# A change to a kernel

A Trainium2 kernel in Tile for eight cores. Each change is traced through the code before it is run; then its result is given, and at the end why.

## The inputs

From the reference program:

~~~python
D_MODEL = 1024
BATCH = 1
SEQ = 1024
DEPTH = 2
DEC_BATCH = 1
DEC_SEQ = 256
PAST_LEN = 128
GRID_W = 64
HEAD_DIM = 64
N_Q_HEADS = 8
N_KV_HEADS = 2
Q_PER_KV = N_Q_HEADS // N_KV_HEADS
Q_WIDTH = N_Q_HEADS * HEAD_DIM
KV_WIDTH = N_KV_HEADS * HEAD_DIM
SG_GROUPS = 8
SG_GROUP_DIM = 64
SG_WIDTH = SG_GROUPS * SG_GROUP_DIM
CHUNK = 128
Q_BLOCK = 128
D_FF = 2048
CONV_W = 3
ROPE_THETA = 10000.0
EPS = 1e-6
IN_WIDTH = Q_WIDTH + 2 * KV_WIDTH + 2 * SG_WIDTH + 2 * D_MODEL
kernel_name = "hybrid_gqa_gmlp_convffn_encoder"
_drawn_inputs = setup_float32
def setup_float32(seed: int = 0) -> dict:
    key = jax.random.key(0)
    ks = jax.random.split(key, 20)
    f32 = jnp.float32
    def nrm(k, shape, fan_in):
        return jax.random.normal(k, shape, f32) * (fan_in ** -0.5)
    def gain(k, shape):
        return 1.0 + 0.02 * jax.random.normal(k, shape, f32)
    return {
        "x_prompt": jax.random.normal(ks[0], (BATCH, SEQ, D_MODEL), f32),
        "x_sample": jax.random.normal(ks[1], (DEC_BATCH, DEC_SEQ, D_MODEL), f32),
        "attn_norm_g": gain(ks[2], (DEPTH, D_MODEL)),
        "w_in": nrm(ks[3], (DEPTH, D_MODEL, IN_WIDTH), D_MODEL),
        "q_norm_g": gain(ks[4], (DEPTH, HEAD_DIM)),
        "k_norm_g": gain(ks[5], (DEPTH, HEAD_DIM)),
        "sg_norm_g": gain(ks[6], (DEPTH, SG_WIDTH)),
        "sg_w": nrm(ks[7], (DEPTH, SG_GROUPS, CHUNK, CHUNK), CHUNK),
        "sg_b": gain(ks[8], (DEPTH, SG_GROUPS, CHUNK)),
        "w_branch_a": nrm(ks[9], (DEPTH, Q_WIDTH, D_MODEL), Q_WIDTH),
        "w_branch_b": nrm(ks[10], (DEPTH, SG_WIDTH, D_MODEL), SG_WIDTH),
        "w_mix_out": nrm(ks[11], (DEPTH, D_MODEL, D_MODEL), D_MODEL),
        "ffn_norm_g": gain(ks[12], (DEPTH, D_MODEL)),
        "w_up": nrm(ks[13], (DEPTH, D_MODEL, 2 * D_FF), D_MODEL),
        "conv_w": nrm(ks[14], (DEPTH, CONV_W, 2 * D_FF), CONV_W),
        "conv_b": 0.02 * jax.random.normal(ks[15], (DEPTH, 2 * D_FF), f32),
        "w_down": nrm(ks[16], (DEPTH, D_FF, D_MODEL), D_FF),
        "final_norm_g": gain(ks[17], (D_MODEL,)),
    }
def setup_float32(seed=0):
    import zlib
    import numpy as np
    out = dict(_drawn_inputs(seed))
    spreads = {}
    factors = {'attn_norm_g': 2.934,
     'q_norm_g': 8.0,
     'k_norm_g': 8.0,
     'sg_norm_g': 5.447,
     'sg_b': 5.84,
     'ffn_norm_g': 2.788,
     'conv_b': 2.707,
     'final_norm_g': 2.871}
    for name, (base, spread) in spreads.items():
        noise = np.random.default_rng([zlib.crc32(name.encode()), seed]).standard_normal(out[name].shape)
        drawn = base * np.exp(spread * noise) if base else spread * noise
        out[name] = __import__('jax').numpy.asarray(drawn.astype(out[name].dtype))
    for name, factor in factors.items():
        out[name] = (out[name] * factor).astype(out[name].dtype)
    return out
def setup_inputs():
    return {k: jnp.asarray(v).astype(jnp.bfloat16) for k, v in setup_float32(0).items()}
~~~

## The kernel

This version passes the check below. Parts that the changes do not touch are left out, as marked.

~~~python
import ml_dtypes
import numpy as np
import concourse.bass as bass
from concourse import mybir
from concourse.kernels.custom_comms.mesh import tile_mesh_allgather_device
BF = mybir.dt.bfloat16
F16 = mybir.dt.float16
F32 = mybir.dt.float32
I32 = mybir.dt.int32
ACT = mybir.ActivationFunctionType
ALU = mybir.AluOpType
AX = mybir.AxisListType
GROUPS = [list(range(8))]
CORES = ("core_a", "core_b", "hbm")
C = 160
EPS = 1e-6
JA = 12
def input_shard_spec():
    return {
        "x_prompt": (None, CORES, None),
        "x_sample": (None, CORES, None),
    }
def rope_tables():
# ... lines 24 to 26 left out
    for r in range(8):
# ... lines 28 to 30 left out
        for d in range(64):
            pos = row if d < 32 else col
            ang = pos * freq[d % 16]
            sign = -1.0 if (d % 32) < 16 else 1.0
            for g in range(2):
                out[r, g * 64 + d, 0] = np.cos(ang)
                out[r, g * 64 + d, 1] = sign * np.sin(ang)
    return out
def swap_index(m):
    return m - m % 32 + (m % 32 + 16) % 32
def kernel(tc, ins, outs):
    nc = tc.nc
# ... lines 43 to 54 left out
    with (
        tc.sbuf_pool(name="wp", bufs=12) as wp,
        tc.sbuf_pool(name="cp", bufs=1) as cp,
        tc.sbuf_pool(name="ap", bufs=1) as ap,
# ... lines 59 to 62 left out
        tc.tile_pool(name="dp", bufs=1, space=bass.MemoryType.DRAM) as dp,
    ):
        mm = nc.tensor.matmul
        sync_dep = mybir.DependencyInfo(mybir.DependencyClass.Sync, mybir.DependencyReason.DATA)
        wq = []
        def wload(dst, src):
            i = nc.sync.dma_start(dst, src).ins
            if len(wq) >= 3:
                tc.add_manual_dep(i, wq[-3].name, sync_dep, reason="weight queue depth")
            wq.append(i)
        def W(src):
            t = wp.tile([128, src.shape[1], src.shape[2]], BF, tag="w", name="w")
            k = src.shape[1]
            n = 2 if k * src.shape[2] > 2048 else 1
            for a in range(n):
                sl = slice(a * k // n, (a + 1) * k // n)
                wload(t[:, sl], src[:, sl])
            return t
        def pa_(name, shape=None, dt=F32):
            return pA.tile(shape or [128, 512], dt, tag="a", name=name)
        def ps_(name, shape=None):
            return pS.tile(shape or [128, 512], F32, tag="s", name=name)
        def pt_(name, shape, dt=F32):
            return pT.tile(shape, dt, tag="t", name=name)
        xp = ap.tile([128, 1024], BF, tag="y", name="xp")
        xs = ap.tile([32, 1024], BF, tag="ys", name="xs")
        nc.sync.dma_start(xp[:], ins["x_prompt"][0])
        nc.sync.dma_start(xs[:], ins["x_sample"][0])
        cst = cp.tile([128, 512], BF, name="cst")
        nc.scalar.dma_start(cst[:], consts_d[:])
        pra = cp.tile([16, 128], BF, name="pra")
        nc.scalar.dma_start(pra[:], ins["attn_norm_g"].rearrange("l (t p) -> (l t) p", p=128))
        onesd = cp.tile([128, 128], BF, name="onesd")
        nc.gpsimd.memset(onesd[:], 1.0 / 1024)
        epst = cp.tile([128, 1], F32, name="epst")
        nc.gpsimd.memset(epst[:], EPS)
        pr = ap.tile([128, 3, 128], BF, tag="sends", name="pr", bufs=2)
        nc.gpsimd.memset(pr[:], 0.0)
        for r0, nm in ((0, "q_norm_g"), (2, "k_norm_g")):
# ... lines 102 to 106 left out
        rope = ap.tile([128, 2, C], F32, tag="uT", name="rope", bufs=2)
# ... lines 108 to 114 left out
        sgw = ap.tile([128, 2, 8, 128], BF, tag="fT", name="sgw")
        sgg = cp.tile([128, 2, 512], BF, name="sgg")
        sgb = cp.tile([2, 2, 4, 128], BF, name="sgb")
        def sg_loads():
            for l in range(2):
                nc.sync.dma_start(sgg[:, l], ins["sg_norm_g"][l : l + 1, :].to_broadcast([128, 512]))
                nc.sync.dma_start(sgw[:, l], ins["sg_w"][l].rearrange("g (a b) q -> (g a) b q", a=16))
                nc.sync.dma_start(sgb[:, l], ins["sg_b"][l].rearrange("(i h) p -> h i p", h=2))
        identb = cst[:, 0:128]
        permb = cst[:, 128:256]
        blk = cst[:, 256:384]
        sel = cst[0:2, 384:512]
        permh = cp.tile([128, 128], F16, name="permh")
        nones = cp.tile([128, 128], BF, name="nones")
        nc.gpsimd.memset(nones[:], -1.0)
        mpads = []
        for i in range(2):
            mp = cp.tile([128, 128], BF, name=f"mpad{i}")
            nc.gpsimd.memset(mp[:], 0.0)
            mpads.append(mp)
        nc.scalar.preload_act_table_set("natural_log_exp_and_others")
        x = cp.tile([128, 8, C], F32, name="x")
        oT = cp.tile([128, 4, C], BF, name="oT")
        ybT = cp.tile([128, 4, C], BF, name="ybT")
        recv = {}
        for l in range(2):
            for pc, nj in ((0, JA), (1, 16 - JA)):
                rv = cp.tile([128, 10, 8 * nj], F16, name=f"recv{l}{pc}")
# ... lines 143 to 147 left out
        ga = cp.tile([128, 16], F32, name="ga")
        par = cp.tile([128, 3, 128], F32, name="par")
        parb = cp.tile([128, 4], BF, name="parb")
        gsw = cp.tile([128, 4], F32, name="gsw")
        parf = par[:].rearrange("p a b -> p (a b)")
        ropes = {}
        def g_attn(l, t):
            return ga[:, l * 8 + t : l * 8 + t + 1]
        def g_ffn(l, t):
            return parf[:, 16 + l * 8 + t : 17 + l * 8 + t]
        def g_fin(t):
            return parf[:, 32 + t : 33 + t]
        def c_b(l, t):
            return parf[:, 64 + l * 32 + t : 65 + l * 32 + t]
        def c_w(l, w, t):
            i = 128 + l * 96 + w * 32 + t
            return parf[:, i : i + 1]
        def par_setup_a():
            ptp = pt_("ptp", [128, 128], BF)
            nc.tensor.transpose(ptp[:], pr[:, 0, :], identb)
            nc.vector.tensor_copy(par[:, 0, :], ptp[:])
            nc.vector.tensor_copy(parb[:], par[:, 0, 0:4])
        def par_setup_b():
            pg = pt_("pg", [128, 4])
            mm(pg[:], permb, parb[:], start=True, stop=True)
            nc.vector.tensor_copy(gsw[:], pg[:])
            for l in range(2):
                for nm, o in (("k", 2), ("q", 0)):
                    tb = cp.tile([128, 2, C], F32, name=f"rope_{nm}{l}")
                    eng = nc.vector if l == 0 and nm == "k" else nc.gpsimd
                    eng.tensor_scalar(tb[:, 0, :], rope[:, 0, :], par[:, 0, o + l : o + l + 1], None, ALU.mult)
                    eng.tensor_scalar(tb[:, 1, :], rope[:, 1, :], gsw[:, o + l : o + l + 1], None, ALU.mult)
                    ropes[nm, l] = tb
        def par_setup_c():
            ptp = pt_("ptpc", [128, 2, 128], BF)
            for i in range(2):
                nc.tensor.transpose(ptp[:, i, :], pr[:, 1 + i, :], identb)
            nc.vector.tensor_copy(par[:, 1:3, :], ptp[:])
        sgT = cp.tile([128, 2, 8, 128], BF, name="sgT")
        sgTs = cp.tile([128, 2, 8, 32], BF, name="sgTs")
        sgbs = cp.tile([2, 2, 4, 32], BF, name="sgbs")
        def sg_setup(l):
            ptg = pt_("ptg", [128, 8, 128], BF)
            for b in range(8):
                nc.tensor.transpose(ptg[:, b, :], sgw[:, l, b, :], identb)
            nc.vector.tensor_copy(
                sgT[:, l].rearrange("q g (a b) -> q b g a", b=8),
                ptg[:].rearrange("q b (g a) -> q b g a", g=8),
            )
            nc.vector.tensor_copy(sgTs[:, l], sgT[:, l, :, bass.ds(soff, 32)])
            nc.vector.tensor_copy(sgbs[:, l], sgb[:, l, :, bass.ds(soff, 32)])
        def rstd_from(ps, out):
            nc.scalar.activation(out, ps, ACT.Ln, bias=epst[:])
            nc.scalar.activation(out, out, ACT.Exp, scale=-0.5)
        class Norm:
            def __init__(self):
                self.ps = pt_("psn", [128, C])
                self.sq = tp.tile([128, 8, C], BF, tag="sq", name="sq", bufs=1)
            def square(self, t):
                nc.scalar.activation(self.sq[:, t, :], x[:, t, :], ACT.Square)
            def add(self, t, start=None, stop=None):
                mm(self.ps[:], onesd[:], self.sq[:, t, :], start=t == 0 if start is None else start, stop=t == 7 if stop is None else stop)
            def rstd(self):
                rs = tp.tile([128, C], F32, tag="rs", name="rs", bufs=1)
                rstd_from(self.ps[:], rs[:])
                return rs
        def scaled(gain, rs, tag, dt):
            hh = ap.tile([128, 8, C], dt, tag=tag, name=tag)
            for t in range(8):
                nc.vector.scalar_tensor_tensor(hh[:, t, :], x[:, t, :], gain(t), rs[:], ALU.mult, ALU.mult)
            return hh
        def newton(ss, n, out, scale):
            m = tp.tile([128, 4], F32, tag="nw", name="nw")
            a, b = m[0:n, 0:1], m[0:n, 1:2]
            y = out
            nc.vector.tensor_scalar(a, ss, scale, EPS, ALU.mult, ALU.add)
            nc.vector.tensor_scalar(y.bitcast(I32), a.bitcast(I32), -0.5, float(0x5F3759DF), ALU.mult, ALU.add)
            for _ in range(2):
                nc.vector.tensor_tensor(b, y, y, ALU.mult)
                nc.vector.scalar_tensor_tensor(b, b, -0.5, a, ALU.mult, ALU.mult)
                nc.vector.scalar_tensor_tensor(y, b, 1.5, y, ALU.add, ALU.mult)
        def layer(l, norm):
            w_in = ins["w_in"][l].rearrange("(t p) c -> p t c", p=128)
            w_kv = W(w_in[:, :, 512:768])
            w_u = W(w_in[:, :, 768:1280])
            w_q = W(w_in[:, :, 0:512])
            w_vs = W(w_in[:, :, 1280:1792])
# ... lines 235 to 238 left out
            w_a = wp.tile([128, 4, 1024], BF, tag="w", name="w")
# ... lines 240 to 244 left out
            mixd = ins["w_mix_out"][l].rearrange("(t p) c -> p t c", p=128)
            w_m = [W(mixd[:, 4 * i : 4 * i + 4, :]) for i in range(2)]
            upd = ins["w_up"][l].rearrange("(t p) c -> p t c", p=128)
            dnd = ins["w_down"][l].rearrange("(t p) c -> p t c", p=128)
            w_ug, w_uv = [], []
            for i in range(4):
                w_ug.append(W(upd[:, :, 512 * i : 512 * i + 512]))
                w_uv.append(W(upd[:, :, 2048 + 512 * i : 2560 + 512 * i]))
            w_dn = [W(dnd[:, 4 * i : 4 * i + 4, :]) for i in range(4)]
            rs = norm.rstd()
            h = scaled(lambda t: g_attn(l, t), rs, "h", F16)
            def colT(w, ct, k=8, src=None, name="ps", out=None):
                if out is None:
                    out = pa_(name)[:, 0:C]
                src = h if src is None else src
                for t in range(k):
                    mm(out, w[:, t, ct : ct + 128], src[:, t, :], start=t == 0, stop=t == k - 1)
                return out
            send = ap.tile([128, C + 130], F16, tag="send", name="send", bufs=2)
            sends = ap.tile([32, 642], BF, tag="sends", name="sends", bufs=2)
            kv = ap.tile([128, 8, C + 130], F16, tag="kv", name="kv", bufs=2)
            sendv = send[:, C : C + 130].rearrange("p (g d) -> p g d", g=2)
            sendsv = sends[:, 512:642].rearrange("p (g d) -> p g d", g=2)
            nc.gpsimd.memset(sendv[:, :, 64:65], 1.0)
            nc.gpsimd.memset(sendsv[:, :, 64:65], 1.0)
            psk, psv = pa_("psk"), pa_("psv")
            u3 = ps_("u3", [128, 3, C])
            for t in range(8):
                mm(psk[:, 0:C], w_kv[:, t, 0:128], h[:, t, :], start=t == 0, stop=t == 7)
                mm(psv[:, 0:128], h[:, t, 0:128], w_kv[:, t, 128:256], start=t == 0, stop=t == 7)
                for i in range(3):
                    mm(u3[:, i, :], w_u[:, t, i * 128 : i * 128 + 128], h[:, t, :], start=t == 0 and i == 0, stop=t == 7, skip_group_check=True)
            sqk = tp.tile([128, C], BF, tag="sqk", name="sqk", bufs=1)
            kraw = tp.tile([128, C], F16, tag="kraw", name="kraw", bufs=1)
            nc.scalar.activation(sqk[:], psk[:, 0:C], ACT.Square)
            nc.vector.tensor_copy(kraw[:], psk[:, 0:C])
            nc.scalar.copy(sendv[:, :, 0:64], psv[:, 0:128].rearrange("p (g d) -> p g d", g=2))
            def q_mms(b):
                q2 = ps_("q2", [128, 2, C])
                for ii in range(2):
                    i = 2 * b + ii
                    for t in range(8):
                        for e in range(2):
                            mm(
                                q2[e * 64 : e * 64 + 64, ii, :],
                                w_q[:, t, e * 256 + i * 64 : e * 256 + i * 64 + 64],
# ... lines 291 to 304 left out
            rk = tp.tile([128, C], F32, tag="rk", name="rk", bufs=1)
            rstd_from(psm[:], rk[:])
            t1 = tp.tile([128, C], F32, tag="t1k", name="t1", bufs=1)
            t2 = tp.tile([128, C], F32, tag="t2k", name="t2", bufs=1)
# ... lines 309 to 315 left out
            qT = ap.tile([128, 4, C], F16, tag="qT", name="qT", bufs=2)
            def q_norm(b):
                q2v = q2s[b][:].rearrange("p a b -> p (a b)")
                sqq = tp.tile([128, 2 * C], BF, tag="sqq", name="sqq")
                nc.scalar.activation(sqq[:], q2v, ACT.Square)
                pm2 = pa_("pm2", [128, 2 * C])
                mm(pm2[:], blk, sqq[:], start=True, stop=True)
                rq = tp.tile([128, 2 * C], F32, tag="rq", name="rq")
                rstd_from(pm2[:], rq[:])
                qn = tp.tile([128, 2, C], F16, tag="qn", name="qn")
                nc.vector.tensor_tensor(qn[:].rearrange("p a b -> p (a b)"), q2v, rq[:], ALU.mult)
                return qn
            def q_rope(b, qn):
                pw2 = pa_("pw2", [128, 2, C])
                mm(pw2[:], permh[:], qn[:], start=True, stop=True)
                t1 = tp.tile([128, 2, C], F32, tag="t1", name="t1q", bufs=1)
                t2 = tp.tile([128, 2, C], F32, tag="t2", name="t2q", bufs=1)
                cb = ropes["q", l][:, 0:1, :].to_broadcast([128, 2, C])
                sb2 = ropes["q", l][:, 1:2, :].to_broadcast([128, 2, C])
                nc.gpsimd.tensor_tensor(t1[:], qn[:], cb, ALU.mult)
                nc.vector.tensor_tensor(t2[:], pw2[:], sb2, ALU.mult)
                nc.vector.tensor_tensor(qT[:, 2 * b : 2 * b + 2, :], t1[:], t2[:], ALU.add)
# ... lines 338 to 343 left out
            uT = ap.tile([128, 4, C], BF, tag="uT", name="uT", bufs=2)
            def vs_mms(c0, n):
                ps = pa_("psvn")
                for t in range(8):
                    mm(ps[0:n, :], h[:, t, c0 : c0 + n], w_vs[:, t, :], start=t == 0, stop=t == 7)
                return ps
            def vs_norm(ps, n, dst):
                vg = tp.tile([128, 512], F32, tag="vg", name="vg")
                tc.keep_in_program_order(nc.scalar.activation(vg[0:n], ps[0:n], ACT.Gelu_apprx_tanh))
                jk = tp.tile([128, 512], BF, tag="jk", name="jk", bufs=1)
                ss = tp.tile([128, 2], F32, tag="ss", name="ss")
                nc.scalar.activation(jk[0:n], vg[0:n], ACT.Square, accum_out=ss[0:n, 0:1])
                newton(ss[0:n, 0:1], n, ss[0:n, 1:2], 1.0 / 512)
                nc.vector.scalar_tensor_tensor(dst, vg[0:n], ss[0:n, 1:2], sgg[0:n, l], ALU.mult, ALU.mult)
            vsn = ap.tile([128, 512], BF, tag="vsn", name="vsn", bufs=2)
            pvs = vs_mms(128, 32)
            q_rope(0, qn0)
            vs_norm(pvs, 32, sends[:, 0:512])
            gath = dp.tile([256, 642], BF, name=f"gath{l}")
            tile_mesh_allgather_device(tc, gath[:], sends[:], "R p f -> S (R p) f", replica_groups=GROUPS)
            pvs = vs_mms(0, 128)
            q_rope(1, qn1)
            vs_norm(pvs, 128, vsn[:])
            vss = ap.tile([128, 512], BF, tag="vss", name="vss", bufs=2)
            v_s = ap.tile([128, 2, 130], BF, tag="v_s", name="v_s", bufs=2)
            nc.gpsimd.dma_start(v_s[:], gath[:, 512:642].rearrange("(a p) c -> p a c", p=128))
            nc.gpsimd.dma_start(vss[:], gath[bass.ds((pid_g // 4) * 128, 128), 0:512])
            tc.keep_in_program_order(nc.scalar.activation(uT[:, 0:3, :], u3[:], ACT.Gelu_apprx_tanh))
            ps = colT(w_u, 384)
            nc.scalar.activation(uT[:, 3, :], ps, ACT.Gelu_apprx_tanh)
            tg = ap.tile([128, 16, C], BF, tag="tg", name="tg")
            def gates(j0, n):
                pg = pa_("psg", [128, 3, C])
                for j in range(n):
                    colT(w_g[(j0 + j) // 4], ((j0 + j) % 4) * 128, out=pg[:, j, :])
                nc.scalar.activation(tg[:, j0 : j0 + n, :], pg[:, 0:n, :], ACT.Tanh, scale=0.5)
            def spatial(vsrc, wsg, bias, c0, n):
                ps = pa_("pssp", [128, 4, n])
                mm(ps[:], sel, bias, start=True, stop=False, skip_group_check=True)
                for i in range(4):
                    for hf in range(2):
                        g = 2 * i + hf
                        mm(ps[hf * 64 : hf * 64 + 64, i, :], vsrc[:, g * 64 : g * 64 + 64], wsg[:, g, :], start=False, stop=True, skip_group_check=True)
                nc.vector.tensor_tensor(ybT[:, :, c0 : c0 + n], ps[:], uT[:, :, c0 : c0 + n], ALU.mult)
            ks = ap.tile([128, 256], F16, tag="ks", name="ks")
            nc.gpsimd.tensor_copy(ks[:].rearrange("p (r c) -> p r c", r=8), kv[:, :, 128:160])
            qs = ap.tile([128, 128], F16, tag="qs", name="qs")
            nc.gpsimd.tensor_copy(qs[:].rearrange("p (i c) -> p i c", i=4), qT[:, :, 128:160])
            half = [slice(0, 64), slice(64, 128)]
            class Unit:
                def __init__(self, n, i):
                    self.n, self.i = n, i
                    self.q = qs if i is None else qT[:, i, 0:128]
                    self.nk = 2 if i is None else 8
                    self.nb = 1 if i is None else 2
                    self.mxp = tp.tile([128, 2, 2], F32, tag="mxp", name="mxp")
                def scores(self, bs):
                    for b in bs:
                        for e in range(2):
                            S = ps_("S")
                            if self.i is None:
                                mm(S[:, 0:256], qs[half[e], :], ks[half[e], :], start=True, stop=True)
                                nc.vector.tensor_reduce(self.mxp[:, e, 0:1], S[:, 0:256], AX.X, ALU.max)
                            else:
                                mm(S[:], self.q[half[e], :], kv[half[e], 4 * b : 4 * b + 4, 0:128], start=True, stop=True)
                                nc.vector.tensor_reduce(self.mxp[:, e, b : b + 1], S[:], AX.X, ALU.max)
                def rowmax(self):
                    mp = mpads[self.n % 2]
                    nc.vector.tensor_reduce(mp[:, 0:128:64], self.mxp[:, :, 0 : self.nb], AX.X, ALU.max)
                    pm = pt_("pmt", [128, 128], BF)
                    nc.tensor.transpose(pm[:], mp[:], identb)
                    self.mrow = tp.tile([128, 128], BF, tag="mrow", name="mrow")
                    nc.scalar.copy(self.mrow[:], pm[:])
                    self.PT = tp.tile([128, 2, 8, 128], BF, tag="PT", name="PT")
                def probs(self, b):
                    nk = min(4, self.nk)
                    STs = [pa_("ST", [128, nk, 128]) for _ in range(2)]
                    for e in range(2):
                        mm(STs[e][:], nones[half[e], :], self.mrow[half[e], :].unsqueeze(1).to_broadcast([64, nk, 128]), start=True, stop=False, skip_group_check=True)
                    for k in range(nk):
                        for e in range(2):
                            kk = ks[half[e], k * 128 : k * 128 + 128] if self.i is None else kv[half[e], 4 * b + k, 0:128]
                            mm(STs[e][:, k, :], kk, self.q[half[e], :], start=False, stop=True, skip_group_check=True)
                    for e in range(2):
                        nc.scalar.activation(self.PT[:, e, 4 * b : 4 * b + nk, :], STs[e][:], ACT.Exp, scale=0.125)
                def values(self):
                    self.av = pt_("av", [128, 2, 65])
                    for b in range(self.nb):
                        for e in range(2):
                            for kt in range(4 * b, min(4 * b + 4, self.nk)):
                                v = v_s[:, kt, e * 65 : e * 65 + 65] if self.i is None else kv[:, kt, C + e * 65 : C + e * 65 + 65]
                                mm(self.av[:, e, :], self.PT[:, e, kt, :], v, start=kt == 0 and e == 0, stop=kt == self.nk - 1, skip_group_check=True)
                    rc = tp.tile([128, 2], F32, tag="rc", name="rc")
                    nc.vector.reciprocal(rc[:], self.av[:, :, 64])
                    self.on = tp.tile([128, 2, 64], BF, tag="on", name="on")
                    nc.vector.tensor_tensor(self.on[:], self.av[:, :, 0:64], rc[:].unsqueeze(2).to_broadcast([128, 2, 64]), ALU.mult)
                def out(self):
                    po = pt_("po", [128, 128], BF)
                    nc.tensor.transpose(po[:], self.on[:].rearrange("p a b -> p (a b)"), identb)
                    if self.i is None:
                        nc.scalar.copy(oT[:, :, 128:160], po[:].rearrange("p (a b) -> p a b", a=4))
                    else:
                        nc.scalar.copy(oT[:, self.i, 0:128], po[:])
            mT = ap.tile([128, 8, C], BF, tag="mT", name="mT")
            mb = ap.tile([128, 8, C], F32, tag="fT", name="mb")
            def branch_b(t):
                pb = colT(w_b, t * 128, k=4, src=ybT, name="pb")
                nc.vector.scalar_tensor_tensor(mb[:, t, :], tg[:, t, :], 1.0, pb, ALU.add, ALU.mult)
# ... lines 452 to 491 left out
            units[4].out()
            tc.keep_in_program_order(nc.scalar.preload_act_table_set("natural_log_exp_and_others"))
            for t in range(8):
                pa = colT(w_a, t * 128, k=4, src=oT, name="pa")
                ma = tp.tile([128, C], F32, tag="ma", name="ma")
                nc.vector.scalar_tensor_tensor(ma[:], tg[:, 8 + t, :], 1.0, pa, ALU.add, ALU.mult)
                eng = nc.vector if t % 2 else nc.gpsimd
                eng.tensor_tensor(mT[:, t, :], ma[:], mb[:, t, :], ALU.add)
            norm = Norm()
            px = {}
            def mix(o, ks_):
                for t in ks_:
                    mm(px[o][:, 0:C], w_m[t // 4][:, t % 4, o * 128 : o * 128 + 128], mT[:, t, :], start=t == 0, stop=t == 7)
            def mix_out(o):
                nc.vector.scalar_tensor_tensor(x[:, o, :], px[o][:, 0:C], 0.5, x[:, o, :], ALU.mult, ALU.add)
                norm.square(o)
            for o in range(3):
                px[o] = pa_("psx")
                mix(o, range(6))
            for o in range(3):
                mix(o, range(6, 8))
                mix_out(o)
            for o in range(3, 8):
                px[o] = pa_("psx")
                mix(o, range(8))
                mix_out(o)
                norm.add(o - 3)
            for o in range(5, 8):
                norm.add(o)
            rs = norm.rstd()
            h2 = scaled(lambda t: g_ffn(l, t), rs, "h", F16)
            fT = ap.tile([128, 16, C], BF, tag="fT", name="fT")
            EA = ap.tile([128, 3, 4, 2, JA], F16, tag="EA", name="EA", bufs=2)
            EB = ap.tile([128, 3, 4, 2, 16 - JA], F16, tag="EB", name="EB", bufs=2)
            cc = {}
            def up_tile(k):
                if 5 <= k < 8:
                    return ps_("psu3")
                return pa_("psu") if k % 5 < 3 else pt_("psu2", [128, 512])
            def up_mm(ps, k, t):
                j, w = k // 2, (w_ug, w_uv)[k % 2]
                mm(ps[:, 0:C], w[j // 4][:, t, (j % 4) * 128 : (j % 4) * 128 + 128], h2[:, t, :], start=t == 0, stop=t == 7)
            def up_out(ps, k):
                j, hf = k // 2, k % 2
                ft = hf * 16 + j
                E, jj = (EA, j) if j < JA else (EB, j - JA)
                c1 = tp.tile([128, C], F32, tag=f"c1{hf}", name="c1")
                nc.scalar.activation(c1[:], ps[:, 0:C], ACT.Identity, bias=c_b(l, ft), scale=c_w(l, 1, ft))
                nc.scalar.copy(
                    E[:, 1:3, 0:4:2, hf, jj].rearrange("p w e -> p e w"),
                    ps[:, 0:256].rearrange("p (a b) -> p a b", b=128)[:, :, 0:2],
                )
                nc.scalar.copy(
                    E[:, 0:2, 1:4:2, hf, jj].rearrange("p w e -> p e w"),
                    ps[:, 126:190].rearrange("p (a b) -> p a b", b=32)[:, :, 0:2],
                )
                nc.vector.scalar_tensor_tensor(c1[:, 1:C], ps[:, 0 : C - 1], c_w(l, 0, ft), c1[:, 1:C], ALU.mult, ALU.add)
                c3 = tp.tile([128, C], BF, tag=f"c3{hf}", name="c3")
                nc.vector.scalar_tensor_tensor(c3[:, 0 : C - 1], ps[:, 1:C], c_w(l, 2, ft), c1[:, 0 : C - 1], ALU.mult, ALU.add)
                cc[k] = c3
                if hf == 1:
                    n = C - 1
                    gl = tp.tile([128, C], BF, tag="gl", name="gl")
                    nc.scalar.activation(gl[:, 0:n], cc[k - 1][:, 0:n], ACT.Gelu_apprx_tanh)
                    (nc.gpsimd if j < 14 else nc.vector).tensor_tensor(fT[:, j, 0:n], gl[:, 0:n], c3[:, 0:n], ALU.mult)
            def exchange(pc, E):
                tile_mesh_allgather_device(tc, recv[l, pc][:, 1:9, :], E[:, 1].rearrange("p e h j -> p (e h j)"), "R p f -> S p R f", replica_groups=GROUPS)
            def patch(pc, E, nj, j0):
                first = None
                rv = recv[l, pc][:].rearrange("p r (e f) -> p r e f", e=4)
                for wsl, e0, off, se in ((0, 0, pid_v, 1), (2, 1, pid_v + 2, 0)):
                    first = nc.vector.tensor_copy(
                        E[:, wsl, e0:4:2].rearrange("p e h j -> p e (h j)"),
                        rv[:, bass.ds(off, 1), se:4:2, :].rearrange("p o e f -> p (o e) f"),
                    )
                ce = tp.tile([128, 3, 4, 2, nj], F32, tag=f"ce{pc}", name="ce", bufs=1)
                for w in range(3):
                    i = 128 + l * 96 + w * 32
                    wv = parf[:, i : i + 32].rearrange("p (h j) -> p h j", h=2)[:, :, j0 : j0 + nj]
                    nc.vector.tensor_tensor(ce[:, w], E[:, w], wv.unsqueeze(1).to_broadcast([128, 4, 2, nj]), ALU.mult)
                i = 64 + l * 32
                bv = parf[:, i : i + 32].rearrange("p (h j) -> p h j", h=2)[:, :, j0 : j0 + nj]
                nc.vector.tensor_tensor(ce[:, 1], ce[:, 1], bv.unsqueeze(1).to_broadcast([128, 4, 2, nj]), ALU.add)
                nc.vector.tensor_tensor(ce[:, 0], ce[:, 0], ce[:, 2], ALU.add)
                nc.vector.tensor_tensor(ce[:, 0], ce[:, 0], ce[:, 1], ALU.add)
                ge = tp.tile([128, 4, nj], F32, tag=f"ge{pc}", name="ge", bufs=1)
                nc.scalar.activation(ge[:], ce[:, 0, :, 0, :], ACT.Gelu_apprx_tanh)
                for e0, c0, c1, st in ((0, 0, 129, 128), (1, 127, 160, 32)):
                    nc.vector.tensor_tensor(
                        fT[:, j0 : j0 + nj, c0:c1:st].rearrange("p j e -> p e j"),
                        ge[:, e0:4:2, :],
                        ce[:, 0, e0:4:2, 1, :],
                        ALU.mult,
                    )
                return first.ins
            first = [up_tile(k) for k in range(5)]
            for t in range(8):
                for k in range(5):
                    up_mm(first[k], k, t)
            for k in range(5):
                up_out(first[k], k)
            for k in range(5, 32):
                ps = up_tile(k)
                for t in range(8):
                    up_mm(ps, k, t)
                if k == 30:
                    with tc.issue_after(patch(0, EA, JA, 0)):
                        up_out(ps, k)
                else:
                    up_out(ps, k)
                if k == 2 * JA - 1:
                    exchange(0, EA)
            exchange(1, EB)
            dn = [ps_(f"dn{i}", [128, 3, C]) for i in range(3)]
            def dmm(o, j):
                mm(
                    dn[o // 3][:, o % 3, :],
                    w_dn[j // 4][:, j % 4, o * 128 : o * 128 + 128],
                    fT[:, j, :],
                    start=(j == 0 and o % 3 == 0),
                    stop=j == 15,
                    skip_group_check=True,
                )
            for o in range(8):
                for j in range(JA):
                    dmm(o, j)
            patch(1, EB, 16 - JA, JA)
            tc.keep_in_program_order(nc.scalar.preload_act_table_set("natural_log_exp_and_others"))
            norm = Norm()
            turn = [0, 3, 6, 1, 4, 7, 2, 5]
            for n, o in enumerate(turn):
                for j in range(JA, 16):
                    dmm(o, j)
                nc.vector.tensor_tensor(x[:, o, :], dn[o // 3][:, o % 3, :], x[:, o, :], ALU.add)
                norm.square(o)
                if n >= 3:
                    norm.add(turn[n - 3], n == 3, False)
            for n in range(5, 8):
                norm.add(turn[n], False, n == 7)
            return norm
        with tc.manual_schedule(engines={mybir.EngineType.PE}):
            norm = Norm()
            for src, n, c0 in ((xp, 128, 0), (xs, 32, 128)):
                ptx = pa_("ptx", [128, 8, n], BF)
                for t in range(8):
                    nc.tensor.transpose(ptx[:, t, :], src[:, t * 128 : (t + 1) * 128], identb[0:n, 0:n])
                nc.scalar.activation(norm.sq[:, :, c0 : c0 + n], ptx[:], ACT.Square)
                nc.vector.tensor_copy(x[:, :, c0 : c0 + n], ptx[:])
            pga = pt_("pga", [128, 16], BF)
            nc.tensor.transpose(pga[:], pra[:], identb[0:16, 0:16])
            nc.vector.tensor_copy(ga[:], pga[:])
            nc.vector.tensor_copy(permh[:], permb)
            for t in range(8):
                norm.add(t)
            for l in range(2):
                norm = layer(l, norm)
            rs = norm.rstd()
            yT = scaled(g_fin, rs, "mT", BF)
            y = ap.tile([128, 1024], BF, tag="y", name="y")
            pty = pa_("pty", [128, 8, 128], BF)
            for t in range(8):
                nc.tensor.transpose(pty[:, t, :], yT[:, t, 0:128], identb)
            nc.vector.tensor_copy(y[:].rearrange("p (a b) -> p a b", a=8), pty[:])
            ys = ap.tile([32, 1024], BF, tag="ys", name="ys")
            pty = pa_("ptys", [128, 8, 128], BF)
            for t in range(8):
                nc.tensor.transpose(pty[0:32, t, :], yT[:, t, 128:160], identb)
            nc.vector.tensor_copy(ys[:].rearrange("p (a b) -> p a b", a=8), pty[0:32])
        yall = dp.tile([1024, 1024], BF, name="yall")
        ysall = dp.tile([256, 1024], BF, name="ysall")
        tile_mesh_allgather_device(tc, yall[:], y[:], "R p f -> S (R p) f", replica_groups=GROUPS)
        tile_mesh_allgather_device(tc, ysall[:], ys[:], "R p f -> S (R p) f", replica_groups=GROUPS)
        nc.sync.dma_start(outs[0][0], yall[:])
        nc.sync.dma_start(outs[1][0], ysall[:])
~~~

## The check

Each version is built for the chip and then run in the instruction-level simulator with its race detector on. The run must end, and the outputs must be finite and agree with the reference within bounds. A version can fail by a data race, a semaphore race, a deadlock, NaN or inf, wrong values, a read of memory that it has not written, or a refusal by the build. The simulator fills memory that was never written with NaN and refuses most reads of bytes that still belong to an earlier tile. Tile gives a tile its slot at its first write; tiles of one tag take their slots in the order in which the code first writes them, while other ready work may be reordered; a deadlock over slots is found when the kernel is built.

## Change 1, to the kernel above

~~~diff
--- before.py
+++ after.py
@@ -36,6 +36,12 @@
                 out[r, g * 64 + d, 0] = np.cos(ang)
                 out[r, g * 64 + d, 1] = sign * np.sin(ang)
     return out
+def part(a, h):
+    st = a.ap[-1][0]
+    head = [list(d) for d in a.ap[:-1]]
+    if h == 0:
+        return bass.AP(a.tensor, a.offset + 48 * st, head + [[st, 64]])
+    return bass.AP(a.tensor, a.offset, head + [[112 * st, 2], [st, 48]])
 def swap_index(m):
     return m - m % 32 + (m % 32 + 16) % 32
 def kernel(tc, ins, outs):
@@ -133,7 +139,7 @@
             nc.gpsimd.memset(mp[:], 0.0)
             mpads.append(mp)
         nc.scalar.preload_act_table_set("natural_log_exp_and_others")
-        x = cp.tile([128, 8, C], F32, name="x")
+        x = [cp.tile([128, 8, w], F32, name=f"x{w}") for w in (64, 96)]
         oT = cp.tile([128, 4, C], BF, name="oT")
         ybT = cp.tile([128, 4, C], BF, name="ybT")
         recv = {}
@@ -199,23 +205,33 @@
         def rstd_from(ps, out):
             nc.scalar.activation(out, ps, ACT.Ln, bias=epst[:])
             nc.scalar.activation(out, out, ACT.Exp, scale=-0.5)
+        WID = (64, 96)
+        def half_shape(h, n=None):
+            lead = [128] if n is None else [128, n]
+            return lead + [WID[h]]
+        def like(a, h):
+            return a if h == 0 else a.rearrange("p (a b) -> p a b", a=2)
         class Norm:
             def __init__(self):
-                self.ps = pt_("psn", [128, C])
-                self.sq = tp.tile([128, 8, C], BF, tag="sq", name="sq", bufs=1)
-            def square(self, t):
-                nc.scalar.activation(self.sq[:, t, :], x[:, t, :], ACT.Square)
-            def add(self, t, start=None, stop=None):
-                mm(self.ps[:], onesd[:], self.sq[:, t, :], start=t == 0 if start is None else start, stop=t == 7 if stop is None else stop)
-            def rstd(self):
-                rs = tp.tile([128, C], F32, tag="rs", name="rs", bufs=1)
-                rstd_from(self.ps[:], rs[:])
+                self.sq = [tp.tile(half_shape(h, 8), BF, tag=f"sq{h}", name="sq", bufs=1) for h in range(2)]
+                self.ps, self.cnt = [None, None], [0, 0]
+            def square(self, t0, t1, h):
+                nc.scalar.activation(self.sq[h][:, t0:t1, :], x[h][:, t0:t1, :], ACT.Square)
+            def add(self, t0, t1, h):
+                if self.ps[h] is None:
+                    self.ps[h] = pt_("psn", half_shape(h))
+                for t in range(t0, t1):
+                    mm(self.ps[h][:], onesd[:], self.sq[h][:, t, :], start=self.cnt[h] == 0, stop=self.cnt[h] == 7)
+                    self.cnt[h] += 1
+            def rstd(self, h):
+                rs = tp.tile(half_shape(h), F32, tag=f"rs{h}", name="rs", bufs=1)
+                rstd_from(self.ps[h][:], rs[:])
                 return rs
-        def scaled(gain, rs, tag, dt):
-            hh = ap.tile([128, 8, C], dt, tag=tag, name=tag)
+        def scale(dst, gain, rs, h):
             for t in range(8):
-                nc.vector.scalar_tensor_tensor(hh[:, t, :], x[:, t, :], gain(t), rs[:], ALU.mult, ALU.mult)
-            return hh
+                d = dst(t)
+                sh = (lambda a: a) if len(d.shape) == 2 else (lambda a: like(a, h))
+                nc.vector.scalar_tensor_tensor(d, sh(x[h][:, t, :]), gain(t), sh(rs[:]), ALU.mult, ALU.mult)
         def newton(ss, n, out, scale):
             m = tp.tile([128, 4], F32, tag="nw", name="nw")
             a, b = m[0:n, 0:1], m[0:n, 1:2]
@@ -226,7 +242,7 @@
                 nc.vector.tensor_tensor(b, y, y, ALU.mult)
                 nc.vector.scalar_tensor_tensor(b, b, -0.5, a, ALU.mult, ALU.mult)
                 nc.vector.scalar_tensor_tensor(y, b, 1.5, y, ALU.add, ALU.mult)
-        def layer(l, norm):
+        def layer(l, begin):
             w_in = ins["w_in"][l].rearrange("(t p) c -> p t c", p=128)
             w_kv = W(w_in[:, :, 512:768])
             w_u = W(w_in[:, :, 768:1280])
@@ -251,8 +267,7 @@
                 w_ug.append(W(upd[:, :, 512 * i : 512 * i + 512]))
                 w_uv.append(W(upd[:, :, 2048 + 512 * i : 2560 + 512 * i]))
             w_dn = [W(dnd[:, 4 * i : 4 * i + 4, :]) for i in range(4)]
-            rs = norm.rstd()
-            h = scaled(lambda t: g_attn(l, t), rs, "h", F16)
+            h = ap.tile([128, 8, C], F16, tag="h", name="h")
             def colT(w, ct, k=8, src=None, name="ps", out=None):
                 if out is None:
                     out = pa_(name)[:, 0:C]
@@ -267,13 +282,19 @@
             sendsv = sends[:, 512:642].rearrange("p (g d) -> p g d", g=2)
             nc.gpsimd.memset(sendv[:, :, 64:65], 1.0)
             nc.gpsimd.memset(sendsv[:, :, 64:65], 1.0)
-            psk, psv = pa_("psk"), pa_("psv")
+            psk = pa_("psk")
             u3 = ps_("u3", [128, 3, C])
+            u4 = pa_("u4", [128, C])
+            def first(hf):
+                for t in range(8):
+                    mm(part(psk[:, 0:C], hf), w_kv[:, t, 0:128], part(h[:, t, :], hf), start=t == 0, stop=t == 7, skip_group_check=True)
+                    for i in range(3):
+                        mm(part(u3[:, i, :], hf), w_u[:, t, i * 128 : i * 128 + 128], part(h[:, t, :], hf), start=t == 0 and i == 0 and hf == 0, stop=t == 7, skip_group_check=True)
+                    mm(part(u4[:], hf), w_u[:, t, 384:512], part(h[:, t, :], hf), start=t == 0, stop=t == 7, skip_group_check=True)
+            begin(lambda t, hf: part(h[:, t, :], hf), lambda t: g_attn(l, t), first)
+            psv = pa_("psv")
             for t in range(8):
-                mm(psk[:, 0:C], w_kv[:, t, 0:128], h[:, t, :], start=t == 0, stop=t == 7)
                 mm(psv[:, 0:128], h[:, t, 0:128], w_kv[:, t, 128:256], start=t == 0, stop=t == 7)
-                for i in range(3):
-                    mm(u3[:, i, :], w_u[:, t, i * 128 : i * 128 + 128], h[:, t, :], start=t == 0 and i == 0, stop=t == 7, skip_group_check=True)
             sqk = tp.tile([128, C], BF, tag="sqk", name="sqk", bufs=1)
             kraw = tp.tile([128, C], F16, tag="kraw", name="kraw", bufs=1)
             nc.scalar.activation(sqk[:], psk[:, 0:C], ACT.Square)
@@ -369,8 +390,7 @@
             nc.gpsimd.dma_start(v_s[:], gath[:, 512:642].rearrange("(a p) c -> p a c", p=128))
             nc.gpsimd.dma_start(vss[:], gath[bass.ds((pid_g // 4) * 128, 128), 0:512])
             tc.keep_in_program_order(nc.scalar.activation(uT[:, 0:3, :], u3[:], ACT.Gelu_apprx_tanh))
-            ps = colT(w_u, 384)
-            nc.scalar.activation(uT[:, 3, :], ps, ACT.Gelu_apprx_tanh)
+            tc.keep_in_program_order(nc.scalar.activation(uT[:, 3, :], u4[:], ACT.Gelu_apprx_tanh))
             tg = ap.tile([128, 16, C], BF, tag="tg", name="tg")
             def gates(j0, n):
                 pg = pa_("psg", [128, 3, C])
@@ -498,35 +518,49 @@
                 eng = nc.vector if t % 2 else nc.gpsimd
                 eng.tensor_tensor(mT[:, t, :], ma[:], mb[:, t, :], ALU.add)
             norm = Norm()
-            px = {}
-            def mix(o, ks_):
-                for t in ks_:
-                    mm(px[o][:, 0:C], w_m[t // 4][:, t % 4, o * 128 : o * 128 + 128], mT[:, t, :], start=t == 0, stop=t == 7)
-            def mix_out(o):
-                nc.vector.scalar_tensor_tensor(x[:, o, :], px[o][:, 0:C], 0.5, x[:, o, :], ALU.mult, ALU.add)
-                norm.square(o)
-            for o in range(3):
-                px[o] = pa_("psx")
-                mix(o, range(6))
-            for o in range(3):
-                mix(o, range(6, 8))
-                mix_out(o)
-            for o in range(3, 8):
-                px[o] = pa_("psx")
-                mix(o, range(8))
-                mix_out(o)
-                norm.add(o - 3)
-            for o in range(5, 8):
-                norm.add(o)
-            rs = norm.rstd()
-            h2 = scaled(lambda t: g_ffn(l, t), rs, "h", F16)
+            def sums(name, h, o0, o1, pool):
+                return (pool.tile(half_shape(h, o1 - o0), F32, tag="a" if pool is pA else "s", name=name), o0, o1, h)
+            def acc(g, wt, src, k, first, last):
+                t, o0, o1, h = g
+                for o in range(o0, o1):
+                    mm(like(t[:, o - o0, :], h), wt[:, o * 128 : o * 128 + 128], part(src[:, k, :], h), start=first and o == o0, stop=last, skip_group_check=True)
+            def mixk(g, ks_):
+                t, o0, o1, h = g
+                for k in ks_:
+                    acc(g, w_m[k // 4][:, k % 4, :], mT, k, k == 0, k == 7)
+            def mix_out(g):
+                t, o0, o1, h = g
+                xv = x[h][:, o0:o1, :]
+                nc.vector.scalar_tensor_tensor(xv, t[:], 0.5, xv, ALU.mult, ALU.add)
+                norm.square(o0, o1, h)
+            g0, g1 = sums("mx0", 0, 0, 4, pS), sums("mx1", 0, 4, 8, pS)
+            mixk(g0, range(6))
+            mixk(g1, range(6))
+            mixk(g0, range(6, 8))
+            mix_out(g0)
+            mixk(g1, range(6, 8))
+            mix_out(g1)
+            h2 = ap.tile([128, 8, C], F16, tag="h", name="h2")
+            gs = [sums("mx2", 1, 0, 3, pS), sums("mx3", 1, 3, 6, pA), sums("mx4", 1, 6, 7, pA), sums("mx5", 1, 7, 8, pA)]
+            mixk(gs[0], range(8))
+            mix_out(gs[0])
+            norm.add(0, 4, 0)
+            mixk(gs[1], range(8))
+            mix_out(gs[1])
+            norm.add(4, 8, 0)
+            scale(lambda t: part(h2[:, t, :], 0), lambda t: g_ffn(l, t), norm.rstd(0), 0)
+            mixk(gs[2], range(8))
+            mix_out(gs[2])
+            mixk(gs[3], range(8))
+            mix_out(gs[3])
+            norm.add(0, 6, 1)
             fT = ap.tile([128, 16, C], BF, tag="fT", name="fT")
             EA = ap.tile([128, 3, 4, 2, JA], F16, tag="EA", name="EA", bufs=2)
             EB = ap.tile([128, 3, 4, 2, 16 - JA], F16, tag="EB", name="EB", bufs=2)
             cc = {}
             def up_tile(k):
-                if 5 <= k < 8:
-                    return ps_("psu3")
+                if k < 5:
+                    return pt_("psu0", [128, 512]) if k == 0 else ps_("psu3") if k < 4 else pa_("psu")
                 return pa_("psu") if k % 5 < 3 else pt_("psu2", [128, 512])
             def up_mm(ps, k, t):
                 j, w = k // 2, (w_ug, w_uv)[k % 2]
@@ -584,12 +618,19 @@
                         ALU.mult,
                     )
                 return first.ins
-            first = [up_tile(k) for k in range(5)]
-            for t in range(8):
-                for k in range(5):
-                    up_mm(first[k], k, t)
+            lead = [up_tile(k) for k in range(5)]
+            def up_lead(hf):
+                for t in range(8):
+                    for k in range(5):
+                        w = (w_ug, w_uv)[k % 2]
+                        j = k // 2
+                        mm(part(lead[k][:, 0:C], hf), w[j // 4][:, t, (j % 4) * 128 : (j % 4) * 128 + 128], part(h2[:, t, :], hf), start=t == 0, stop=t == 7, skip_group_check=True)
+            up_lead(0)
+            norm.add(6, 8, 1)
+            scale(lambda t: part(h2[:, t, :], 1), lambda t: g_ffn(l, t), norm.rstd(1), 1)
+            up_lead(1)
             for k in range(5):
-                up_out(first[k], k)
+                up_out(lead[k], k)
             for k in range(5, 32):
                 ps = up_tile(k)
                 for t in range(8):
@@ -602,64 +643,89 @@
                 if k == 2 * JA - 1:
                     exchange(0, EA)
             exchange(1, EB)
-            dn = [ps_(f"dn{i}", [128, 3, C]) for i in range(3)]
-            def dmm(o, j):
-                mm(
-                    dn[o // 3][:, o % 3, :],
-                    w_dn[j // 4][:, j % 4, o * 128 : o * 128 + 128],
-                    fT[:, j, :],
-                    start=(j == 0 and o % 3 == 0),
-                    stop=j == 15,
-                    skip_group_check=True,
-                )
-            for o in range(8):
-                for j in range(JA):
-                    dmm(o, j)
+            def dnk(g, ks_):
+                for k in ks_:
+                    acc(g, w_dn[k // 4][:, k % 4, :], fT, k, k == 0, k == 15)
+            def dn_out(g):
+                t, o0, o1, h = g
+                xv = x[h][:, o0:o1, :]
+                nc.vector.tensor_tensor(xv, t[:], xv, ALU.add)
+                norm.square(o0, o1, h)
+            norm = Norm()
+            g0, g1 = sums("dn0", 0, 0, 4, pS), sums("dn1", 0, 4, 8, pS)
+            dnk(g0, range(JA))
+            dnk(g1, range(JA))
+            dnk(g0, range(JA, 16))
+            dn_out(g0)
+            dnk(g1, range(JA, 16))
+            dn_out(g1)
             patch(1, EB, 16 - JA, JA)
             tc.keep_in_program_order(nc.scalar.preload_act_table_set("natural_log_exp_and_others"))
-            norm = Norm()
-            turn = [0, 3, 6, 1, 4, 7, 2, 5]
-            for n, o in enumerate(turn):
-                for j in range(JA, 16):
-                    dmm(o, j)
-                nc.vector.tensor_tensor(x[:, o, :], dn[o // 3][:, o % 3, :], x[:, o, :], ALU.add)
-                norm.square(o)
-                if n >= 3:
-                    norm.add(turn[n - 3], n == 3, False)
-            for n in range(5, 8):
-                norm.add(turn[n], False, n == 7)
-            return norm
+            gs = [sums("dn2", 1, 0, 3, pS), sums("dn3", 1, 3, 6, pA), sums("dn4", 1, 6, 7, pA), sums("dn5", 1, 7, 8, pA)]
+            dnk(gs[0], range(JA))
+            norm.add(0, 4, 0)
+            dnk(gs[1], range(JA))
+            norm.add(4, 8, 0)
+            dnk(gs[2], range(JA))
+            dnk(gs[3], range(JA))
+            def begin(dst, gain, first, between=None):
+                scale(lambda t: dst(t, 0), gain, norm.rstd(0), 0)
+                for n, g in enumerate(gs):
+                    dnk(g, range(JA, 16))
+                    dn_out(g)
+                    if n == 0 and between is not None:
+                        between()
+                norm.add(0, 6, 1)
+                first(0)
+                norm.add(6, 8, 1)
+                scale(lambda t: dst(t, 1), gain, norm.rstd(1), 1)
+                first(1)
+            return begin
         with tc.manual_schedule(engines={mybir.EngineType.PE}):
             norm = Norm()
             for src, n, c0 in ((xp, 128, 0), (xs, 32, 128)):
                 ptx = pa_("ptx", [128, 8, n], BF)
                 for t in range(8):
                     nc.tensor.transpose(ptx[:, t, :], src[:, t * 128 : (t + 1) * 128], identb[0:n, 0:n])
-                nc.scalar.activation(norm.sq[:, :, c0 : c0 + n], ptx[:], ACT.Square)
-                nc.vector.tensor_copy(x[:, :, c0 : c0 + n], ptx[:])
+                for hf, d0, s0, w in ((0, 0, 48, 64), (1, 0, 0, 48), (1, 48, 112, 16)) if n == 128 else ((1, 64, 0, 32),):
+                    nc.scalar.activation(norm.sq[hf][:, :, d0 : d0 + w], ptx[:, :, s0 : s0 + w], ACT.Square)
+                    nc.vector.tensor_copy(x[hf][:, :, d0 : d0 + w], ptx[:, :, s0 : s0 + w])
             pga = pt_("pga", [128, 16], BF)
             nc.tensor.transpose(pga[:], pra[:], identb[0:16, 0:16])
             nc.vector.tensor_copy(ga[:], pga[:])
             nc.vector.tensor_copy(permh[:], permb)
-            for t in range(8):
-                norm.add(t)
+            for hf in range(2):
+                norm.add(0, 8, hf)
+            def begin0(dst, gain, first):
+                for hf in range(2):
+                    scale(lambda t: dst(t, hf), gain, norm.rstd(hf), hf)
+                    first(hf)
+            begin = begin0
             for l in range(2):
-                norm = layer(l, norm)
-            rs = norm.rstd()
-            yT = scaled(g_fin, rs, "mT", BF)
-            y = ap.tile([128, 1024], BF, tag="y", name="y")
-            pty = pa_("pty", [128, 8, 128], BF)
-            for t in range(8):
-                nc.tensor.transpose(pty[:, t, :], yT[:, t, 0:128], identb)
-            nc.vector.tensor_copy(y[:].rearrange("p (a b) -> p a b", a=8), pty[:])
-            ys = ap.tile([32, 1024], BF, tag="ys", name="ys")
-            pty = pa_("ptys", [128, 8, 128], BF)
-            for t in range(8):
-                nc.tensor.transpose(pty[0:32, t, :], yT[:, t, 128:160], identb)
-            nc.vector.tensor_copy(ys[:].rearrange("p (a b) -> p a b", a=8), pty[0:32])
-        yall = dp.tile([1024, 1024], BF, name="yall")
-        ysall = dp.tile([256, 1024], BF, name="ysall")
-        tile_mesh_allgather_device(tc, yall[:], y[:], "R p f -> S (R p) f", replica_groups=GROUPS)
-        tile_mesh_allgather_device(tc, ysall[:], ys[:], "R p f -> S (R p) f", replica_groups=GROUPS)
-        nc.sync.dma_start(outs[0][0], yall[:])
-        nc.sync.dma_start(outs[1][0], ysall[:])
+                begin = layer(l, begin)
+            yT = [ap.tile(half_shape(hf, 8), BF, tag=("mT", "tg")[hf], name=f"yT{hf}") for hf in range(2)]
+            rows = [
+                [(0, 64, 48)],
+                [(0, 48, 0), (48, 16, 112), (64, 32, None)],
+            ]
+            def emit(hf):
+                n = (64, 96)[hf]
+                y = ap.tile([n, 1024], BF, tag=("y", "ys")[hf], name="y")
+                for c in range(2):
+                    pty = pt_("pty", [n, 4, 128], BF)
+                    for t in range(4):
+                        src = yT[hf][:, 4 * c + t]
+                        nc.tensor.transpose(pty[:, t, :], src, identb)
+                    nc.vector.tensor_copy(y[:, c * 512 : c * 512 + 512].rearrange("p (a b) -> p a b", a=4), pty[:])
+                    ya = wp.tile([n, 8, 512], BF, tag="w", name="ya")
+                    tile_mesh_allgather_device(tc, ya[:], y[:, c * 512 : c * 512 + 512], "R p f -> S p R f", replica_groups=GROUPS)
+                    for p0, np_, r0 in rows[hf]:
+                        if r0 is None:
+                            o = outs[1][0].rearrange("(r p) f -> p r f", r=8)[:, :, c * 512 : c * 512 + 512]
+                        else:
+                            o = outs[0][0].rearrange("(r p) f -> p r f", r=8)[r0 : r0 + np_, :, c * 512 : c * 512 + 512]
+                        nc.sync.dma_start(o, ya[p0 : p0 + np_])
+            def last(hf):
+                if hf == 1:
+                    emit(1)
+            begin(lambda t, hf: yT[hf][:, t], g_fin, last, lambda: emit(0))
~~~

### Trace

1. The hunks, in the diff's order.
 - `part(a, h)`: AP helper, half 0 = columns 48..111, half 1 = 0..47 and 112..159.
 - `x` becomes two F32 tiles of widths 64 and 96.
 - `Norm`, `scale`, `like`: split tags `sq0/sq1` and `rs0/rs1`; `psn` is created at the first `add`.
 - `layer(l, begin)`: `h` is filled by a callback; `psk`, `u3` and new `u4` are accumulated by `first(hf)`.
 - u4's Gelu replaces `colT(w_u, 384)`.
 - Mix: `sums` groups mx0..mx5 in tags "s" and "a"; `h2` is written in halves.
 - `up_tile` and `up_lead`: five lead banks as pT 1, pS 3, pA 1.
 - Down: half 0 runs before `patch(1)`; half 1 finishes inside the next `begin`.
 - Startup copies are split; output goes by `emit` through `ya` in tag "w".

2. Column map. `part` with h=1 gives `[[112*st, 2], [st, 48]]`: 0..47, then 112..159. Startup copies `(0, 0, 48, 64)`, `(1, 0, 0, 48)`, `(1, 48, 112, 16)` and, for the sample, `(1, 64, 0, 32)`. Local columns of half 1 are therefore 0..47 = 0..47, 48..63 = 112..127, 64..95 = sample 0..31 (global 128..159). `like` splits 96 as 2 x 48, the same order. `scale` picks the 3-D view when `d.shape` has three dims and the plain one for `yT`. The partition dim stays first in `head`. Shapes agree throughout.

3. Written bits in `first`. Does the second `start` in psk damage half 0? For hf=0, t=0 clears the bank, t=1..7 add. For hf=1, t=0 clears all bits of the bank again, but half 0 already got its t=7. The Trainium skill's PSUM page states that `first_mm` clears bits and not data, so half 0 keeps its sums. u4 and the lead banks follow the same pattern. u3 has three regions: the start is only at t=0, i=0, hf=0; i=1 and i=2 and all of hf=1 meet clear bits, overwrite on t=0 and add afterwards. `acc` starts only at k=0, o=o0, and its neighbours' columns in that bank are clear at k=0. These sums are right.

4. Norm counts. Half 0: `add(0, 4, 0)`, `add(4, 8, 0)`; half 1: `add(0, 6, 1)`, `add(6, 8, 1)`. `cnt` goes 0..7, with start at 0 and stop at 7. The squares for 0..5 of half 1 come from groups 0..3 and 3..6, both before that `add`. Tiles 6 and 7 come from the two single-tile groups, before `add(6, 8, 1)`. In the down phase `begin` runs all four groups before `add(0, 6, 1)`.

5. PSUM slots. The pool sizes stand in left-out lines; the former code's 3 `psu`, 2 `psu2`, 3 `dn` fit eight banks as 3/2/3. Mix: mx0, mx1, mx2 take "s"; mx3, mx4, mx5 take "a". The lead then needs three "s", whose readers are the `mix_out` calls already traced, one "a" after mx3, and one "t". At that time "t" holds psn1 only, since psn0 was read by `norm.rstd(0)` before `up_lead(0)`. Down: dn0..dn2 in "s", dn3..dn5 in "a". In the next layer psk and u4 follow the `dn_out` calls, u3 follows dn0. psv takes the third "a".

6. Does u4 starve tag "a"? It is held until its Gelu, past `pm2`, `pw2` and both `psvn`. The other two slots rotate: psk and psv end at their copies, and the following tiles each end at an ACT or DVE read. `q_mms` is partly left out, though its tile is `ps_("q2")`, in "s" beside u3. None of the printed "a" users before the Gelu needs three at once. `gates` comes later. No cycle of slots appears.

7. The moved patch. `dnk(g0, range(JA, 16))` now reads fT rows 12..15 before `patch(1, EB, 16 - JA, JA)` is traced. The patch writes `c0:c1:st` = 0:129:128 and 127:160:32, that is columns 0, 128, 127, 159. Half 0 reads 48..111, disjoint from all four, and those columns come from the ordinary `fT[:, j, 0:n]` product. Half 1 holds all four patched columns; it reads rows 12..15 only in `begin`, after the patch. Column 159, which n=159 leaves unwritten, is read only after its patch: rows 0..11 by `patch(0, ...)` at k=30, before any down matmul. Neither stale nor unwritten data is reached.

8. Closures. Layer 0's `begin` is called within layer 1. It captures layer 0's own `norm`, `gs`, `fT` and `w_dn`; at return `norm` is the down Norm and `gs` the dn list. `begin0` captures the outer `norm`, which the loop no longer rebinds. `first` is a function in `layer`, the old list is now `lead`, and `patch` has its own local `first`.

9. Can weights deadlock? Layer 1's `W` calls are traced before layer 0's last use of `w_dn`. Twelve slots hold ug/uv (8) and dn (4) at that point. w_kv and w_u, the only new weights that `first` needs, are first in line for slots that the up phase releases. Later loads wait for w_dn, whose remaining matmuls depend on recv and patch, not on those loads. Tile already lets every load of a layer be traced ahead of earlier tiles' readers.

10. Tag "h": h2's last readers are the up matmuls, before layer 1's `h`. `yT` uses "mT" and "tg", whose last readers in layer 1 come no later than the mix, and fits them. `y` is `[64,1024]` and `[96,1024]`, the same bytes per partition as xp and xs. x is 2048+3072 = 5120 bytes, sq 1024+1536 = 2560, rs 256+384 = 640, each equal to before. Space does not grow.

11. Output. Each transpose takes `yT[hf][:, 4c+t]` `[128, n]` to `[n,128]`, a 1 KiB pty of even unit-step bf16 runs. `ya` is 8*512*2 = 8192 bytes, a weight slot. Rows go to 48..111, 0..47, 112..127 and sample 0..31, both column halves: everything is written once. Question: can a peer write `ya` while this core still reads the former weight there? The gather writes a Tile tile whose slot comes only after release; the collective has ready signals that its peers wait for. The helper's body is not printed. The same `"R p f -> S p R f"` form into SBUF serves `recv`, though there on dedicated tiles; partition counts 64 and 96 are new here. Nothing printed lets the write pass the release.

12. Engine rules. `mix_out` and `dn_out` run on VectorE with one PSUM input. GpSimd gets no new PSUM operand. Starts at partition 48 occur only in DMAs out of `ya`. The two uT Gelus and the preload stay in program order on ScalarE; the squares need no set of their own.

13. Weighing. No printed line yields a race, a cycle, a bad shape or a wrong column. The riskiest new accesses are the fT reads before `patch(1)`, closed by `a.offset + 48 * st` with 64 columns, and the gathers into recycled "w" slots, closed by Tile's release and ready signals as far as shown. The forecast is a pass, with the unseen gather helper as the remaining risk.

Verdict before the run: it passes the check (chance of passing: 77 in 100).

### Result

The version passed the check.

## Why change 1 passed

A near version deadlocked:

~~~text
concourse.bass_interp.DeadlockException: Deadlock detected!
Tile psu2_1455 (needed by I-1460, InstMatmult from kernel.py::627) is waiting for a slot of tag 't' of pool 'pT' (bufs=2); all of that tag's slots are held by psn_1441, psu2_1454.
Tile w_2348 (needed by I-2349, InstDMACopy from kernel.py::75) is waiting for a slot of tag 'w' (without tag= or offset=, a tile's tag is its name) of pool 'wp' (bufs=12); all of that tag's slots are held by w_271, w_274, w_277, w_280, w_283, w_286, w_289, w_292, w_295, w_298, w_301, w_304.
If the tiles on a line above must be live at the same time, raise bufs= for their tag or give some of them another tag.
[cut]
~~~

From that version to this one:

~~~diff
--- before.py
+++ after.py
@@ -560,6 +560,6 @@
             cc = {}
             def up_tile(k):
-                if 5 <= k < 8:
-                    return ps_("psu3")
+                if k < 5:
+                    return pt_("psu0", [128, 512]) if k == 0 else ps_("psu3") if k < 4 else pa_("psu")
                 return pa_("psu") if k % 5 < 3 else pt_("psu2", [128, 512])
             def up_mm(ps, k, t):
@@ -713,5 +713,5 @@
                 y = ap.tile([n, 1024], BF, tag=("y", "ys")[hf], name="y")
                 for c in range(2):
-                    pty = pa_("pty", [n, 4, 128], BF)
+                    pty = pt_("pty", [n, 4, 128], BF)
                     for t in range(4):
                         src = yT[hf][:, 4 * c + t]
~~~

The rule comes from the code and the message: the PE order is fixed (`manual_schedule`), and pool 'pT' has two slots, `bufs=2`.

The tightest place is the lead. `norm.add(0, 6, 1)` opens the psn of half 1. It is released only by `norm.rstd(1)`, which needs `norm.add(6, 8, 1)`, and that follows `up_lead(0)` on PE. So one slot of tag 't' is left for the lead.

`if k < 5:` with `pt_("psu0", [128, 512]) if k == 0` takes exactly that one. Tiles 1 to 3 go to 's', whose mx0, mx1 and mx2 are already read, and tile 4 goes to 'a'.

The near version sent k=3 and k=4 to `pt_("psu2", [128, 512])`. The message shows the result: psu2_1455 waits while psn_1441 and psu2_1454 hold both slots. The w_2348 line is likely a consequence.

The other hunk closes a second place. At `between()`, dn3 to dn5 already hold tag 'a' (three slots by the old code's use), and their last matmuls follow `emit(0)` on PE. A `pty` from `pa_` would wait on them; `pt_` finds psn of half 0 read and psn of half 1 not begun. That second deadlock was not run.

The trace in hindsight. The forecast was right. Step 5 decided it: "one "t"" beside "psn1 only" makes two, the `bufs=2` that the message later confirmed. One risk was passed over: steps 5 and 11 never placed `pty` among the live tiles at `emit(0)`, where dn3, dn4 and dn5 hold 'a'; step 11 took up only its size and layout.

Step 5's 3/2/3 was inferred, since the pool lines are left out; the message confirms only the 2. Steps 6 and 9 lean on left-out lines, step 11 on the unprinted gather helper. The pass settles the doubts on slots, weights and `ya` for the build and simulator, not for a chip.

To carry over. When a change interleaves halves under a fixed PE order, list at each first write the tiles of that tag still live, and, where they hold all of that tag's slots, check that at least one's release does not need a matmul placed later on PE.
